# A change to a kernel

A Trainium2 kernel in Tile for eight cores. Each change is traced through the code before it is run; then its result is given, and at the end why.

## The inputs

From the reference program:

~~~python
D_MODEL = 2048
BATCH = 1
SEQ = 256
DEPTH = 1
PLE_DIM = 256
HGRN_HEADS = 8
HGRN_HEAD_DIM = 128
HGRN_WIDTH = HGRN_HEADS * HGRN_HEAD_DIM
HGRN_CHUNK = 64
MOBA_HEADS = 8
MOBA_HEAD_DIM = 128
MOBA_WIDTH = MOBA_HEADS * MOBA_HEAD_DIM
MOBA_BLOCK = 256
MOBA_TOPK = 3
MOBA_QBLOCK = 64
ROPE_THETA = 10000.0
N_GROUPS = 4
EXPERTS_PER_GROUP = 8
N_EXPERTS = N_GROUPS * EXPERTS_PER_GROUP
TOPK_IN_GROUP = 2
D_EXPERT = 512
MOE_ROW_BLOCK = 128
IN_COLS = 4 * HGRN_WIDTH + 3 * MOBA_WIDTH + 2 * D_MODEL
EPS = 1e-6
NEG_INF = -1e30
kernel_name = "hybrid_hgrn2_moba_hmoe_block"
_drawn_inputs = setup_float32
def setup_float32(seed: int = 0) -> dict:
    key = jax.random.key(0)
    ks = jax.random.split(key, 20)
    f32 = jnp.float32
    nrm = lambda k, shape, s: jax.random.normal(k, shape, f32) * s
    gain = lambda k, shape: 1.0 + 0.02 * jax.random.normal(k, shape, f32)
    return {
        "x": nrm(ks[0], (BATCH, SEQ, D_MODEL), 1.0),
        "p": nrm(ks[1], (DEPTH, BATCH, SEQ, PLE_DIM), 1.0),
        "norm_mix_g": gain(ks[2], (DEPTH, D_MODEL)),
        "w_in": nrm(ks[3], (DEPTH, D_MODEL, IN_COLS), D_MODEL ** -0.5),
        "hgrn_lb_raw": nrm(ks[4], (DEPTH + 1, HGRN_WIDTH), 0.5),
        "hgrn_norm_g": gain(ks[5], (DEPTH, HGRN_HEAD_DIM)),
        "w_up_hgrn": nrm(ks[6], (DEPTH, HGRN_WIDTH, D_MODEL), HGRN_WIDTH ** -0.5),
        "w_up_moba": nrm(ks[7], (DEPTH, MOBA_WIDTH, D_MODEL), MOBA_WIDTH ** -0.5),
        "w_out": nrm(ks[8], (DEPTH, D_MODEL, D_MODEL), D_MODEL ** -0.5),
        "norm_ffn_g": gain(ks[9], (DEPTH, D_MODEL)),
        "w_router_group": nrm(ks[10], (DEPTH, D_MODEL, N_GROUPS), D_MODEL ** -0.5),
        "w_router_expert": nrm(ks[11], (DEPTH, D_MODEL, N_EXPERTS), D_MODEL ** -0.5),
        "w_exp_gate": nrm(ks[12], (DEPTH, N_EXPERTS, D_MODEL, D_EXPERT), D_MODEL ** -0.5),
        "w_exp_up": nrm(ks[13], (DEPTH, N_EXPERTS, D_MODEL, D_EXPERT), D_MODEL ** -0.5),
        "w_exp_down": nrm(ks[14], (DEPTH, N_EXPERTS, D_EXPERT, D_MODEL), D_EXPERT ** -0.5),
        "norm_ple_g": gain(ks[15], (DEPTH, D_MODEL)),
        "w_ple_gate": nrm(ks[16], (DEPTH, D_MODEL, D_MODEL), D_MODEL ** -0.5),
        "w_ple_proj": nrm(ks[17], (DEPTH, PLE_DIM, D_MODEL), PLE_DIM ** -0.5),
        "norm_final_g": gain(ks[18], (D_MODEL,)),
    }
def setup_float32(seed=0):
    import zlib
    import numpy as np
    out = dict(_drawn_inputs(seed))
    spreads = {}
    factors = {'hgrn_norm_g': 3.319, 'norm_ple_g': 49.601, 'norm_final_g': 8.09, 'norm_ffn_g': 2.817}
    for name, (base, spread) in spreads.items():
        noise = np.random.default_rng([zlib.crc32(name.encode()), seed]).standard_normal(out[name].shape)
        drawn = base * np.exp(spread * noise) if base else spread * noise
        out[name] = __import__('jax').numpy.asarray(drawn.astype(out[name].dtype))
    for name, factor in factors.items():
        out[name] = (out[name] * factor).astype(out[name].dtype)
    return out
def setup_inputs():
    return {k: jnp.asarray(v).astype(jnp.bfloat16) for k, v in setup_float32(0).items()}
~~~

## The kernel

This version passes the check below. Parts that the changes do not touch are left out, as marked.

~~~python
import numpy as np
import ml_dtypes
from contextlib import ExitStack
import concourse.bass as bass
import concourse.tile as tile
from concourse import mybir
from concourse.libnrt import PhysicalAddress, get_dma_mask_from_physical, logical_to_physical_core_id
BF = mybir.dt.bfloat16
H16 = mybir.dt.float16
F32 = mybir.dt.float32
U8 = mybir.dt.uint8
I32 = mybir.dt.int32
A = mybir.ActivationFunctionType
O = mybir.AluOpType
AX = mybir.AxisListType
ET = mybir.EngineType
ALL8 = ("core_a", "core_b", "hbm")
GROUPS = [list(range(8))]
EPS = 1e-6
D = 2048
STEP = 32
NLE = "natural_log_exp_and_others"
EXPSET = "exp_and_others"
def input_shard_spec():
    return {
        "hgrn_lb_raw": (None, ALL8),
        "w_up_hgrn": (None, None, ALL8),
        "w_up_moba": (None, None, ALL8),
        "w_out": (None, None, ALL8),
        "norm_ffn_g": (None, ALL8),
        "w_router_group": (None, ALL8, None),
        "w_router_expert": (None, ALL8, None),
        "w_exp_gate": (None, ALL8, None, None),
        "w_exp_up": (None, ALL8, None, None),
        "w_exp_down": (None, ALL8, None, None),
        "norm_ple_g": (None, ALL8),
        "w_ple_gate": (None, None, ALL8),
        "w_ple_proj": (None, None, ALL8),
        "norm_final_g": (ALL8,),
    }
def _constants():
    p = np.arange(128)
    inv = (10000.0 ** (-np.arange(64, dtype=np.float32) / np.float32(64))).astype(np.float32)
    ang = np.arange(256, dtype=np.float32)[None, :] * inv[:, None]
    trig = np.concatenate([np.concatenate([np.cos(ang)] * 2, 0), np.concatenate([np.sin(ang)] * 2, 0)], 1)
    rot = np.zeros((128, 128))
    rot[p[:64] + 64, p[:64]] = -1.0
    rot[p[64:] - 64, p[64:]] = 1.0
    tri = (p[:, None] < p[None, :]).astype(np.float32)
    iota = np.tile(np.arange(32)[None, :], (128, 1))
    ehot = (p[:, None] // 32 == np.arange(4)[None, :]).astype(np.float32)
    b = np.concatenate([np.eye(128), tri, rot, iota, ehot, p[:, None] % 32], 1).astype(np.float32)
    m = [(p[:, None] == p[None, :])]
    for l in range(7):
        h = 1 << l
        s, t = p[:, None], p[None, :]
        m.append((s // (2 * h) == t // (2 * h)) & (s % (2 * h) < h) & (t % (2 * h) >= h))
    return trig.astype(np.float16), b.astype(ml_dtypes.bfloat16), np.concatenate(m, 1).astype(np.uint8)
def kernel(tc, ins, outs):
    nc = tc.nc
    trig, cb, cm = _constants()
    trig_d = nc.inline_tensor(trig, name="cst_trig")
    cb_d = nc.inline_tensor(cb, name="cst_bf16")
    cm_d = nc.inline_tensor(cm, name="cst_u8")
    pid = nc.partition_id()
    V, S, G, T, SP = nc.vector, nc.scalar, nc.gpsimd, nc.tensor, nc.sync
    w_in = ins["w_in"][0]
    with ExitStack() as ctx:
        ctx.enter_context(nc.allow_non_contiguous_dma("small parameter loads"))
        wp = ctx.enter_context(tc.sbuf_pool(name="wp", bufs=27))
        mp = ctx.enter_context(tc.sbuf_pool(name="mp", bufs=1))
        pp = ctx.enter_context(tc.psum_pool(name="pp", bufs=8))
        def ps(shape, dt=F32):
            return pp.tile(shape, dt, name="ps", tag="ps")
        def sb(name, shape, dt=F32, tag=None, bufs=None):
            if tag is None:
                return mp.tile(shape, dt, name=name)
            return mp.tile(shape, dt, name=name, tag=tag, bufs=bufs or 1)
        def tmp(name, shape=(128, 256), dt=F32):
            return mp.tile(list(shape), dt, name=name, tag="t1", bufs=8)
        def big(name, tag, dt, pat, **kw):
            n = 4160 if dt in (BF, H16) else 2080
            t = mp.tile([128, n], dt, name=name, tag=tag)
            return t[:, 0:n - n // 65].rearrange(pat, **kw)
        dmas = []
        def wload(srcs, shape, sub=None, into=None, grain=512):
            t = wp.tile([128] + shape, BF, name="w", tag="w") if into is None else into
            dsts = [t[:]] if sub is None else sub(t)
            for d_, s_ in zip(dsts, srcs):
                n_ = d_.shape[1]
                m_ = max(1, n_ * d_.shape[2] // grain)
                for h_ in range(m_):
                    r_ = slice(h_ * n_ // m_, (h_ + 1) * n_ // m_)
                    i_ = SP.dma_start(out=d_[:, r_], in_=s_[:, r_])
                    ahead = 6 if grain == 512 else 4
                    if len(dmas) >= ahead:
                        tc.add_manual_dep(
                            i_.ins, dmas[-ahead].ins.name,
                            mybir.DependencyInfo(mybir.DependencyClass.Sync, mybir.DependencyReason.DATA),
                            reason="pace the weight stream",
                        )
                    dmas.append(i_)
            return t
        def allgather(stream, send, recv, pat="R p f -> S p R f"):
            with tc.collective(replica_groups=GROUPS, shared_outs=[recv], sems=1, stream=stream) as cc:
                (r,) = cc.sems
                inc = cc.remote_dma_broadcast_einops(recv, send, remote_sem=r, repeat=pat)
                cc.wait_inc(r, inc, acquire=[recv])
        def to_rank0(stream, send, recv, a):
            with tc.collective(replica_groups=GROUPS, shared_outs=[recv[:, a]], sems=1, stream=stream) as cc:
                (r,) = cc.sems
                for arm in tc.SwitchCoreId([ET.Pool], n=256):
                    rank = arm.logical % 8
                    to = logical_to_physical_core_id(arm.logical - rank, arm.node_id_4, trn_type="TRN2")
                    pa, mask = PhysicalAddress.from_phys(to), get_dma_mask_from_physical(arm.pa.phys, to)
                    cc.remote_dma(recv[:, a, rank, :], send, remote_sem=r, pid=pa.pnc, routing_id=pa.rid, dma_engine_mask=mask)
                    if rank == 0:
                        n = 0
# ... lines 119 to 121 left out
                        cc.wait_inc(r, n, acquire=[recv[:, a]])
        def swap(stream, send, recv):
            with tc.collective(replica_groups=GROUPS, shared_outs=[recv], sems=1, stream=stream) as cc:
                (r,) = cc.sems
                for arm in tc.SwitchCoreId([ET.Pool], n=256):
                    rank = arm.logical % 8
                    to = logical_to_physical_core_id(arm.logical - rank + (rank ^ 1), arm.node_id_4, trn_type="TRN2")
                    pa, mask = PhysicalAddress.from_phys(to), get_dma_mask_from_physical(arm.pa.phys, to)
                    cc.remote_dma(recv, send, remote_sem=r, pid=pa.pnc, routing_id=pa.rid, dma_engine_mask=mask)
                    back = get_dma_mask_from_physical(to, arm.pa.phys)
                    cc.wait_inc(r, bin(back).count("1"), acquire=[recv])
        def kp(ap):
            return ap.rearrange("(k p) c -> p k c", p=128)
        def head_cols(base):
            return kp(w_in[:, bass.ds(pid * 128 + base, 128)])
        ctx.enter_context(tc.manual_schedule(engines={ET.PE, ET.Activation, ET.DVE, ET.SP}))
        cstb = sb("cstb", [128, 421], BF)
        S.dma_start(out=cstb[:], in_=cb_d[:, :])
        x_sb = big("x_sb", "B0", BF, "p (a d) -> p a d", a=2)
        xs = ins["x"][0].rearrange("(a p) d -> p a d", p=128)
        for a in range(2):
            SP.dma_start(out=x_sb[:, a, :], in_=xs[:, a, :])
        rows = sb("rows", [19, 128], BF)
        S.dma_start(out=rows[0:16, :], in_=ins["norm_mix_g"][0].rearrange("(k p) -> k p", p=128))
        SP.dma_start(out=rows[16:17, :], in_=ins["hgrn_norm_g"][:, :])
        SP.dma_start(out=rows[17:19, :], in_=ins["hgrn_lb_raw"][:, :])
        identb, trib, rotb = cstb[:, 0:128], cstb[:, 128:256], cstb[:, 256:384]
        iotab, ehot = cstb[:, 384:416], cstb[:, 416:420]
        own_, oth_, pair_ = pid % 2, (pid + 1) % 2, (pid // 2) * 256
        def pair_cols(base):
            return [wload([kp(w_in[kk * 1024:(kk + 1) * 1024, bass.ds(pair_ + base, 256)])], [8, 256], grain=1024) for kk in range(2)]
        w_fq = pair_cols(oth_ * 1024)
        w_vg = pair_cols(own_ * 1024 + 2048)
        cstm = sb("cstm", [128, 8, 128], U8)
        SP.dma_start(out=cstm[:], in_=cm_d[:, :].rearrange("p (l c) -> p l c", l=8))
        w_kq = pair_cols(oth_ * 1024 + 4096)
        trigf = sb("trigf", [128, 512], H16)
        SP.dma_start(out=trigf[:], in_=trig_d[:, :])
        w_mv = wload([head_cols(6144)], [16, 128], grain=1024)
        w_g = {}
        for nm, base in (("a", 7168), ("b", 9216)):
            for kk in range(2):
                w_g[nm, kk] = wload([kp(w_in[kk * 1024:(kk + 1) * 1024, bass.ds(pid * 256 + base, 256)])], [8, 256], grain=1024)
        w_uh = wload([kp(ins["w_up_hgrn"][0])], [8, 256])
        w_um = wload([kp(ins["w_up_moba"][0])], [8, 256])
        w_o = [wload([kp(ins["w_out"][0, kk * 1024:(kk + 1) * 1024, :])], [8, 256]) for kk in range(2)]
        gfin_b = sb("gfin_b", [128, 256], BF)
        wr_b = sb("wr_b", [128, 2, 36], BF)
        epsb = sb("epsb", [128, 1])
        V.memset(epsb[:], EPS)
        onesf = sb("onesf", [128, 256])
        G.memset(onesf[:], 1.0)
        onesb = sb("onesb", [128, 128], BF)
        G.memset(onesb[:], 1.0)
        identf = sb("identf", [128, 128])
        G.tensor_copy(out=identf[:], in_=identb)
        identh = sb("identh", [128, 128], H16)
        G.tensor_copy(out=identh[:], in_=identb)
        causal = sb("causal", [128, 128])
        G.tensor_scalar(out=causal[:], in0=trib, scalar1=-1e30, scalar2=None, op0=O.mult)
        acc = sb("acc", [128, 2, 128])
        G.memset(acc[:], 0.0)
        S.preload_act_table_set(NLE)
        ss0 = sb("ss0", [128, 2])
        jk = [sb("jk%d" % a, [128, D], BF, tag="B%d" % (4 + a)) for a in range(2)]
        S.activation(out=jk[0][:], in_=x_sb[:, 0, :], func=A.Square, accum_out=ss0[:, 0:1])
        pr = ps([128, 19], BF)
        T.transpose(pr[:], rows[:], identb[0:19, 0:19])
        par = sb("par", [128, 19])
        V.tensor_copy(out=par[:], in_=pr[:])
        g_mix, g_hn, lbr = par[:, 0:16], par[:, 16:17], par[:, 17:19]
        V.scalar_tensor_tensor(out=jk[1][:], in0=x_sb[:, 1, :], scalar=1.0, in1=x_sb[:, 1, :], op0=O.mult, op1=O.mult,
                               accum_out=ss0[:, 1:2])
        xh = big("xh", "B1", H16, "p (k t) -> p k t", k=16)
        xl = big("xl", "B2", H16, "p (k t) -> p k t", k=16)
        pts = []
        for k4 in range(4):
            pt = ps([128, 4, 256], BF)
            pts.append(pt)
            for k in range(4):
                for a in range(2):
                    T.transpose(pt[:, k, a * 128:(a + 1) * 128],
                                x_sb[:, a, (k4 * 4 + k) * 128:(k4 * 4 + k + 1) * 128], identb)
        rs = sb("rs", [128, 2])
        dg = tmp("dg", (128, 2, 128))
        th = sb("th", [128, 1])
        V.tensor_sub(out=th[:], in0=lbr[:, 0:1], in1=lbr[:, 1:2])
        V.tensor_scalar(out=th[:], in0=th[:], scalar1=-80.0, scalar2=None, op0=O.max)
        for k4 in range(4):
            for k in range(4):
                kt = k4 * 4 + k
                S.activation(out=xh[:, kt, :], in_=pts[k4][:, k, :], func=A.Copy, scale=g_mix[:, kt:kt + 1])
            if k4 == 0:
                S.activation(out=rs[:], in_=ss0[:], func=A.Ln, scale=1.0 / D, bias=epsb[:, 0:1])
                S.activation(out=rs[:], in_=rs[:], func=A.Exp, scale=-0.5)
                S.activation(out=th[:], in_=th[:], func=A.Exp, scale=-1.0)
            for k in range(4):
                kt = k4 * 4 + k
                V.scalar_tensor_tensor(out=xl[:, kt, :], in0=pts[k4][:, k, :], scalar=g_mix[:, kt:kt + 1],
                                       in1=xh[:, kt, :], op0=O.mult, op1=O.subtract)
            if k4 == 0:
                for a in range(2):
                    V.tensor_scalar(out=dg[:, a, :], in0=identf[:], scalar1=rs[:, a:a + 1], scalar2=None, op0=O.mult)
        rows2 = sb("rows2", [4, 128], BF)
        S.dma_start(out=rows2[0:2, :], in_=ins["norm_ple_g"][0].rearrange("(k p) -> k p", p=128))
        S.dma_start(out=rows2[2:4, :], in_=ins["norm_ffn_g"][0].rearrange("(k p) -> k p", p=128))
        gffn_b = sb("gffn_b", [128, 256], BF)
        grow = sb("grow", [1, 512], BF)
        S.dma_start(out=grow[:, 0:256], in_=ins["norm_ffn_g"][:, :])
        S.dma_start(out=grow[:, 256:512], in_=ins["norm_final_g"][:].rearrange("(a d) -> a d", a=1))
        S.dma_start(out=wr_b[:, :, 0:4], in_=kp(ins["w_router_group"][0]))
        S.dma_start(out=wr_b[:, :, 4:36], in_=kp(ins["w_router_expert"][0]))
        xo = sb("xo", [128, 2, 256], BF)
        G.tensor_copy(out=xo[:], in_=x_sb[:, :, bass.ds(pid * 256, 256)])
        S.preload_act_table_set(EXPSET)
        lb = sb("lb", [128, 1])
        V.tensor_scalar(out=lb[:], in0=th[:], scalar1=1.0, scalar2=None, op0=O.add)
        V.reciprocal(out=lb[:], in_=lb[:])
        hA = sb("hA", [128, 1])
        V.tensor_scalar(out=hA[:], in0=lb[:], scalar1=-0.5, scalar2=0.5, op0=O.mult, op1=O.add)
        hB = sb("hB", [128, 1])
        V.tensor_scalar(out=hB[:], in0=lb[:], scalar1=0.5, scalar2=0.5, op0=O.mult, op1=O.add)
        gn = sb("gn", [128, 1])
        V.tensor_scalar(out=gn[:], in0=g_hn, scalar1=0.5, scalar2=None, op0=O.mult)
        def projT(w, two):
            p_ = ps([128, 256])
            for kt in range(16):
                T.matmul(p_[:], lhsT=w(kt), rhs=xh[:, kt, :], start=kt == 0, stop=kt == 15 and not two)
                if two:
                    T.matmul(p_[:], lhsT=w(kt), rhs=xl[:, kt, :], start=False, stop=kt == 15)
            return p_
        def pair_proj(w, two, blocks=(0, 1), p_=None, mid=None):
            p_ = ps([128, 512]) if p_ is None else p_
            for kt in range(16):
                for b in blocks:
                    w_ = w[kt // 8][:, kt % 8, b * 128:(b + 1) * 128]
                    o_, first, last = p_[:, b * 256:(b + 1) * 256], kt == 0 and b == blocks[0], kt == 15 and b == blocks[-1]
                    T.matmul(o_, lhsT=w_, rhs=xh[:, kt, :], start=first, stop=last and not two)
                    if two:
                        T.matmul(o_, lhsT=w_, rhs=xl[:, kt, :], start=False, stop=last)
                if kt == 7 and mid is not None:
                    mid()
            return p_
        prb = ps([128, 256])
        p_fq = pair_proj(w_fq, False, mid=lambda: T.matmul(prb[:], lhsT=onesf[:, 0:128], rhs=dg[:].rearrange("p a t -> p (a t)"),
                                                           start=True, stop=True))
        rsB = sb("rsB", [128, 256])
        V.tensor_copy(out=rsB[:], in_=prb[:])
        cosR = sb("cosR", [128, 256], tag="cosR")
        sinR = sb("sinR", [128, 256])
        G.tensor_mul(out=cosR[:], in0=trigf[:, 0:256], in1=rsB[:])
        G.tensor_mul(out=sinR[:], in0=trigf[:, 256:512], in1=rsB[:])
        def flat(t):
            return t[:].rearrange("p k t -> p (k t)")
        def mine(t):
            return flat(t)[:, bass.ds(own_ * 256, 256)]
        def theirs(t):
            return flat(t)[:, bass.ds(oth_ * 256, 256)]
        def share(stream, p_, both, recv):
            z = tmp("z_" + stream)
            V.tensor_mul(out=z[:], in0=p_[:, bass.ds(oth_ * 256, 256)], in1=rsB[:])
            swap(stream, z[:], recv[:])
            V.tensor_mul(out=mine(both), in0=p_[:, bass.ds(own_ * 256, 256)], in1=rsB[:])
        z_fq = sb("z_fq", [128, 2, 256], tag="Ta")
        r_fq = sb("r_fq", [128, 256], tag="sndM0")
        share("fq", p_fq, z_fq, r_fq)
        def gate_z(p_, name):
            z = tmp(name)
            V.tensor_mul(out=z[:], in0=p_[:], in1=rsB[:])
            return z
        def tanh_half(z, name, out=None):
            t_ = tmp(name) if out is None else out
            S.activation(out=t_[:] if out is None else out, in_=z, func=A.Tanh, scale=0.5)
            return t_
        t_fq = sb("t_fq", [128, 2, 256], tag="x1")
        S.activation(out=mine(t_fq), in_=mine(z_fq), func=A.Tanh, scale=0.5)
        S.activation(out=theirs(t_fq), in_=r_fq[:], func=A.Tanh, scale=0.5)
        V.tensor_copy(out=theirs(z_fq), in_=r_fq[:])
        zq = z_fq[:, 1, :]
        fg = tmp("fg")
        V.tensor_scalar(out=fg[:], in0=t_fq[:, 0, :], scalar1=hA[:, 0:1], scalar2=hB[:, 0:1], op0=O.mult, op1=O.add)
        V.tensor_scalar(out=fg[:], in0=fg[:], scalar1=1e-19, scalar2=None, op0=O.max)
        kk_ = sb("kk", [128, 256], tag="kk")
        V.tensor_scalar(out=kk_[:], in0=fg[:], scalar1=-1.0, scalar2=1.0, op0=O.mult, op1=O.add)
        kk16 = sb("kk16", [128, 256], H16)
        G.tensor_copy(out=kk16[:], in_=kk_[:])
        q2 = sb("q2", [128, 256], tag="q2")
        V.scalar_tensor_tensor(out=q2[:], in0=t_fq[:, 1, :], scalar=1.0, in1=zq, op0=O.add, op1=O.mult)
        q16 = sb("q16", [128, 256], H16)
        G.tensor_copy(out=q16[:], in_=q2[:])
        S.preload_act_table_set(NLE)
        lf = tmp("lf")
        S.activation(out=lf[:], in_=fg[:], func=A.Ln)
        bb = sb("bb", [128, 256], tag="bb")
        V.tensor_tensor_scan(out=bb[:], data0=onesf[:], data1=lf[:], initial=0.0, op0=O.mult, op1=O.add)
        p_vg = pair_proj(w_vg, True)
        z_vg = sb("z_vg", [128, 2, 256], tag="Tb")
        dd = big("dd", "B0", F32, "p (l t) -> p l t", l=8)
        qd = sb("qd", [128, 8, 256], H16, tag="B5")
        kd = sb("kd", [128, 8, 256], H16, tag="B4")
        r_vg = sb("r_vg", [128, 256], tag="sndM1")
        share("vg", p_vg, z_vg, r_vg)
        for l in range(8):
            h = 1 << l
            nb = 256 // (2 * h)
            b3 = bb[:].rearrange("p (n s h) -> p n s h", s=2, h=h)
            d3 = dd[:, l, :].rearrange("p (n s h) -> p n s h", s=2, h=h)
            ref = b3[:, :, 0, h - 1:h].to_broadcast([128, nb, h])
            V.tensor_sub(out=d3[:, :, 0, :], in0=ref, in1=b3[:, :, 0, :])
            V.tensor_sub(out=d3[:, :, 1, :], in0=b3[:, :, 1, :], in1=ref)
            S.activation(out=dd[:, l, :], in_=dd[:, l, :], func=A.Exp)
            G.tensor_mul(out=kd[:, l, :], in0=dd[:, l, :], in1=kk_[:])
            if l in (4, 7):
                ls = slice(0, 4) if l == 4 else slice(4, 8)
                V.tensor_mul(out=qd[:, ls, :], in0=dd[:, ls, :], in1=q2[:].unsqueeze(1).to_broadcast([128, 4, 256]))
        def level(l):
            p_s = ps([128, 2, 128])
            for i in range(2):
                sl = slice(i * 128, (i + 1) * 128)
                if l < 0:
                    T.matmul(p_s[:, i, :], lhsT=kk16[:, sl], rhs=q16[:, sl], start=True, stop=True)
                else:
                    T.matmul(p_s[:, i, :], lhsT=kd[:, l, sl], rhs=qd[:, l, sl], start=True, stop=True)
            V.copy_predicated(out=acc[:], mask=cstm[:, l + 1:l + 2, :].to_broadcast([128, 2, 128]), data=p_s[:])
        def gate_proj(nm, j, two):
            return projT(lambda kt: w_g[nm, kt // 8][:, kt % 8, j * 128:(j + 1) * 128], two)
        p_kq = pair_proj(w_kq, False, (0,))
        level(-1)
        pair_proj(w_kq, False, (1,), p_kq)
        kr = sb("kr", [128, 512], H16)
        for b in range(2):
            S.activation(out=kr[:, b * 256:(b + 1) * 256], in_=p_kq[:, b * 256:(b + 1) * 256], func=A.Copy)
        p_mv = ps([128, 2, 128])
        for a in range(2):
            for kt in range(16):
                T.matmul(p_mv[:, a, :], lhsT=xh[:, kt, a * 128:(a + 1) * 128], rhs=w_mv[:, kt, :], start=kt == 0, stop=kt == 15)
        vm = sb("vm", [128, 2, 128], H16)
        for a in range(2):
            S.activation(out=vm[:, a, :], in_=p_mv[:, a, :], func=A.Copy, scale=rs[:, a:a + 1])
        gt = {"b": sb("gate_b", [128, 2, 256], tag="Ta")}
        p_gb0 = gate_proj("b", 0, False)
        p_r = ps([128, 512])
        T.matmul(p_r[:], lhsT=rotb, rhs=kr[:], start=True, stop=True)
        kq = sb("kq", [128, 2, 256], H16)
        skq = sb("skq", [128, 256], H16)
        def rope(who, out):
            ra, rb = tmp("ra"), tmp("rb")
            V.tensor_mul(out=ra[:], in0=p_kq[:, bass.ds(who * 256, 256)], in1=cosR[:])
            V.tensor_mul(out=rb[:], in0=p_r[:, bass.ds(who * 256, 256)], in1=sinR[:])
            V.tensor_add(out=out, in0=ra[:], in1=rb[:])
        rope(oth_, skq[:])
        r_kq = sb("r_kq", [128, 256], H16, tag="jk2")
        swap("kq", skq[:], r_kq[:])
        for l in range(0, 4):
            level(l)
        V.tensor_copy(out=theirs(z_vg), in_=r_vg[:])
        V.tensor_mul(out=gt["b"][:, 0, :], in0=p_gb0[:], in1=rsB[:])
        p_vh = ps([128, 2, 128])
        for a in range(2):
            T.transpose(p_vh[:, a, :], z_vg[:, 0, a * 128:(a + 1) * 128], identf[:])
        vh = sb("vh", [128, 2, 128], tag="vh")
        S.activation(out=vh[:], in_=p_vh[:], func=A.Copy)
        zog = z_vg[:, 1, :]
        og3 = sb("og3", [128, 256])
        V.tensor_scalar(out=og3[:], in0=zog, scalar1=-80.0, scalar2=None, op0=O.max)
        S.activation(out=og3[:], in_=og3[:], func=A.Exp, scale=-1.0)
        S.activation(out=og3[:], in_=og3[:], func=A.Ln, bias=onesf[:, 0:1])
        S.activation(out=og3[:], in_=og3[:], func=A.Exp, scale=-1.0)
        p_gb1 = gate_proj("b", 1, False)
        p_s7 = ps([128, 128])
        for l in range(4, 7):
            level(l)
        T.matmul(p_s7[:], lhsT=kd[:, 7, 0:128], rhs=qd[:, 7, 128:256], start=True, stop=True)
        V.scalar_tensor_tensor(out=og3[:], in0=og3[:], scalar=gn[:, 0:1], in1=zog, op0=O.mult, op1=O.mult)
        sc01 = sb("sc01", [128, 128])
        S.activation(out=sc01[:], in_=p_s7[:], func=A.Copy)
        rope(own_, mine(kq))
        V.tensor_copy(out=theirs(kq), in_=r_kq[:])
        p_o = ps([128, 256])
        T.matmul(p_o[:, 0:128], lhsT=vh[:, 0, :], rhs=acc[:, 0, :], start=True, stop=True)
        T.matmul(p_o[:, 128:256], lhsT=vh[:, 0, :], rhs=sc01[:], start=True, stop=False)
        T.matmul(p_o[:, 128:256], lhsT=vh[:, 1, :], rhs=acc[:, 1, :], start=False, stop=True)
        osq = tmp("osq")
        S.activation(out=osq[:], in_=p_o[:], func=A.Square)
        V.tensor_mul(out=gt["b"][:, 1, :], in0=p_gb1[:], in1=rsB[:])
        p_m = ps([128, 256])
        T.matmul(p_m[:], lhsT=onesf[:, 0:128], rhs=osq[:], start=True, stop=True)
        rso = tmp("rso")
        S.activation(out=rso[:], in_=p_m[:], func=A.Ln, scale=0.25 / 128.0, bias=epsb[:, 0:1])
        S.activation(out=rso[:], in_=rso[:], func=A.Exp, scale=-0.5)
        S.preload_act_table_set(EXPSET)
        V.tensor_mul(out=rso[:], in0=rso[:], in1=og3[:])
        oh = tmp("oh")
        V.tensor_mul(out=oh[:], in0=p_o[:], in1=rso[:])
        def hilo(send, src):
            V.tensor_copy(out=send[:, 0:256], in_=src)
            V.tensor_sub(out=send[:, 256:512], in0=src, in1=send[:, 0:256])
        sndH = sb("sndH", [128, 512], H16)
        evH = big("evH", "B3", H16, "p (r f) -> p r f", r=8)
        hilo(sndH, oh[:])
        allgather("e1h", sndH[:], evH)
        scale = 128.0 ** -0.5
        P_ = [sb("P0", [128, 128], H16), sb("P1", [128, 256], H16)]
        p_sc = []
        for a in range(2):
            n = 128 * (a + 1)
            p_s = ps([128, n])
            T.matmul(p_s[:], lhsT=kq[:, 1, a * 128:(a + 1) * 128], rhs=kq[:, 0, 0:n], start=True, stop=True)
            p_sc.append(p_s)
        p_ga0 = gate_proj("a", 0, True)
        for a in range(2):
            n = 128 * (a + 1)
            p_s = p_sc[a]
            sm = tmp("sm%d" % a)
            if a == 1:
                S.activation(out=sm[:, 0:128], in_=p_s[:, 0:128], func=A.Copy)
            V.tensor_add(out=sm[:, n - 128:n], in0=p_s[:, n - 128:n], in1=causal[:])
            mx = sb("mx%d" % a, [128, 1])
            V.reduce_max(out=mx[:], in_=sm[:, 0:n], axis=AX.X)
            V.tensor_scalar(out=mx[:], in0=mx[:], scalar1=-scale, scalar2=None, op0=O.mult)
            sumv = sb("sum%d" % a, [128, 1])
            S.activation(out=sm[:, 0:n], in_=sm[:, 0:n], func=A.Exp, scale=scale, bias=mx[:, 0:1], accum_out=sumv[:])
            V.reciprocal(out=sumv[:], in_=sumv[:])
            V.tensor_scalar(out=P_[a][:], in0=sm[:, 0:n], scalar1=sumv[:, 0:1], scalar2=None, op0=O.mult)
        S.activation(out=gt["b"][:], in_=gt["b"][:], func=A.Tanh, scale=0.5)
        gt["a"] = sb("gate_a", [128, 2, 256], tag="Tb")
        tanh_half(gate_z(p_ga0, "gz")[:], "", out=gt["a"][:, 0, :])
        p_t = ps([128, 3, 128], H16)
        T.transpose(p_t[:, 0, :], P_[0][:], identh[:])
        T.transpose(p_t[:, 1, :], P_[1][:, 0:128], identh[:])
        T.transpose(p_t[:, 2, :], P_[1][:, 128:256], identh[:])
        PT = sb("PT", [128, 3, 128], H16)
        V.tensor_copy(out=PT[:], in_=p_t[:])
        p_om = ps([128, 256])
        T.matmul(p_om[:, 0:128], lhsT=vm[:, 0, :], rhs=PT[:, 0, :], start=True, stop=True)
        T.matmul(p_om[:, 128:256], lhsT=vm[:, 0, :], rhs=PT[:, 1, :], start=True, stop=False)
        T.matmul(p_om[:, 128:256], lhsT=vm[:, 1, :], rhs=PT[:, 2, :], start=False, stop=True)
        sndA = sb("sndA", [128, 256], H16)
        evA = sb("evA", [128, 8, 256], H16, tag="B4")
        V.tensor_copy(out=sndA[:], in_=p_om[:])
        allgather("e1a", sndA[:], evA[:])
        def up_h(j):
            p_ = ps([128, 256])
            for r in range(8):
                for i in range(2):
                    T.matmul(p_[:], lhsT=w_uh[:, r, j * 128:(j + 1) * 128], rhs=evH[:, r, i * 256:(i + 1) * 256],
                             start=r == 0 and i == 0, stop=r == 7 and i == 1)
            return p_
        def gated(nm, j, p_):
            m_ = tmp("m" + nm)
            V.scalar_tensor_tensor(out=m_[:], in0=gt[nm][:, j, :], scalar=1.0, in1=p_[:], op0=O.add, op1=O.mult)
            return m_
        def up_m(j):
            p_ = ps([128, 256])
            for r in range(8):
                T.matmul(p_[:], lhsT=w_um[:, r, j * 128:(j + 1) * 128], rhs=evA[:, r, :], start=r == 0, stop=r == 7)
            return p_
        sndM = [sb("sndM%d" % j, [128, 512], H16, tag="sndM%d" % j) for j in range(2)]
        evM = []
        def merge(j, ma, p_):
            m_ = gated("b", j, p_)
            V.tensor_add(out=m_[:], in0=m_[:], in1=ma[:])
            hilo(sndM[j], m_[:])
            evM.append(big("evM%d" % j, "B%d" % j, H16, "p (r f) -> p r f", r=8))
            allgather("e2%d" % j, sndM[j][:], evM[j])
# ... lines 487 to 496 left out
        V.tensor_copy(out=par2[:], in_=pr2[:])
        g_ple, g_ffn = par2[:, 0:2], par2[:, 2:4]
        V.tensor_scalar(out=g_ple, in0=g_ple, scalar1=1.0 / 32.0, scalar2=None, op0=O.mult)
        p_gr = ps([128, 512])
        T.matmul(p_gr[:], lhsT=onesb[0:1, :], rhs=grow[:], start=True, stop=True)
        V.tensor_scalar(out=gfin_b[:], in0=p_gr[:, 256:512], scalar1=1.0 / 16.0, scalar2=None, op0=O.mult)
        V.tensor_copy(out=gffn_b[:], in_=p_gr[:, 0:256])
# ... lines 504 to 509 left out
        def x1_mm(j, a, rs_):
            for r in rs_:
                kt = 2 * r + j
                for i in range(2):
                    T.matmul(p_x[a][:], lhsT=evM[j][:, r, i * 256 + a * 128:i * 256 + (a + 1) * 128],
                             rhs=w_o[kt // 8][:, kt % 8, :], start=j == 0 and r == 0 and i == 0,
                             stop=j == 1 and r == 7 and i == 1)
# ... lines 517 to 521 left out
        def x1_out(a):
            V.scalar_tensor_tensor(out=x1[:, a, :], in0=p_x[a][:], scalar=0.5, in1=xo[:, a, :], op0=O.mult, op1=O.add)
            S.activation(out=jk2[:], in_=x1[:, a, :], func=A.Square, accum_out=lgs[:, a, 36:37])
            p_xt = ps([128, 2, 128])
            for j in range(2):
                T.transpose(p_xt[:, j, :], x1[:, a, j * 128:(j + 1) * 128], identf[:])
            V.tensor_copy(out=x1T[:, :, a * 128:(a + 1) * 128], in_=p_xt[:])
        def logits(a):
            for j in range(2):
                T.matmul(p_l[a][:], lhsT=x1T[:, j, a * 128:(a + 1) * 128], rhs=wr[:, j, :], start=j == 0, stop=j == 1)
            V.tensor_copy(out=lgs[:, a, 0:36], in_=p_l[a][:])
# ... lines 533 to 545 left out
        V.tensor_mul(out=x1g[:].rearrange("p (a c) -> p a c", a=2), in0=x1[:], in1=gffn_b[:].unsqueeze(1).to_broadcast([128, 2, 256]))
        lg = sb("lg", [128, 2, 40])
        V.tensor_reduce(out=lg[:].rearrange("p a f -> p (a f)"), in_=evL[:].rearrange("p r f -> p f r"), axis=AX.X, op=O.add)
        rs2 = sb("rs2", [128, 2, 1])
        S.activation(out=rs2[:], in_=lg[:, :, 36:37], func=A.Ln, scale=1.0 / D, bias=epsb[:, 0:1])
        S.activation(out=rs2[:], in_=rs2[:], func=A.Exp, scale=-0.5)
        gmx = sb("gmx", [128, 2, 1])
        V.reduce_max(out=gmx[:], in_=lg[:, :, 0:4], axis=AX.X)
        goh = sb("goh", [128, 2, 4])
        V.tensor_tensor(out=goh[:], in0=lg[:, :, 0:4], in1=gmx[:].to_broadcast([128, 2, 4]), op=O.is_equal)
        V.tensor_scalar(out=goh[:], in0=goh[:], scalar1=1e30, scalar2=-1e30, op0=O.mult, op1=O.add)
# ... lines 557 to 565 left out
        V.tensor_tensor(out=selb[:], in0=em[:], in1=m8[:, :, 1:2].to_broadcast([128, 2, 32]), op=O.is_ge)
# ... lines 567 to 571 left out
        V.tensor_scalar(out=sel[:], in0=selb[:], scalar1=-512.0, scalar2=512.0, op0=O.mult, op1=O.add)
        pos = sb("pos", [128, 2, 32], BF)
        V.tensor_add(out=pos[:], in0=sel[:], in1=p_c[:])
# ... lines 575 to 577 left out
        def choose(chosen, pos_):
            for h in range(2):
                for a in range(2):
                    es = slice(16 * h, 16 * h + 16)
                    V.tensor_tensor(out=chosen[:, a, :].rearrange("p (e s) -> p e s", e=32)[:, es, :],
                                    in0=iotab.unsqueeze(1).to_broadcast([128, 16, 32]),
                                    in1=pos_[:, a, es].unsqueeze(2).to_broadcast([128, 16, 32]), op=O.is_equal)
        choose(selm, pos)
        def alltoall(stream, send, recv):
            with tc.collective(replica_groups=GROUPS, shared_outs=[recv], sems=1, stream=stream) as cc:
                (r_,) = cc.sems
                inc = cc.remote_dma_broadcast_einops(recv, send, remote_sem=r_, rearrange="R p S f -> S p R f")
                cc.wait_inc(r_, inc, acquire=[recv])
# ... lines 591 to 609 left out
        V.reduce_max(out=most[:], in_=p_n[:], axis=AX.X)
        most_i = sb("most_i", [128, 1], I32)
        V.tensor_copy(out=most_i[:], in_=most[:])
        gd = sb("gd", [128, 2, 4])
        V.tensor_sub(out=gd[:], in0=lg[:, :, 0:4], in1=gmx[:].to_broadcast([128, 2, 4]))
        V.tensor_mul(out=gd[:], in0=gd[:], in1=rs2[:].to_broadcast([128, 2, 4]))
# ... lines 616 to 620 left out
        V.tensor_copy(out=own[:, :, 0:4], in_=em[:, :, bass.ds(pid * 4, 4)])
        V.tensor_copy(out=own[:, :, 4:5], in_=m8[:, :, 1:2])
        V.tensor_sub(out=own[:], in0=own[:], in1=m8[:, :, 0:1].to_broadcast([128, 2, 5]))
        V.tensor_mul(out=own[:], in0=own[:], in1=rs2[:].to_broadcast([128, 2, 5]))
        eo = sb("eo", [128, 2, 5])
        S.activation(out=eo[:], in_=own[:], func=A.Exp)
        S.preload_act_table_set(EXPSET)
        den = sb("den", [128, 2, 1])
        V.scalar_tensor_tensor(out=den[:], in0=eo[:, :, 4:5], scalar=1.0, in1=gsum[:], op0=O.add, op1=O.mult)
        V.reciprocal(out=den[:], in_=den[:])
        inf5 = sb("inf5", [128, 2, 5])
        V.tensor_mul(out=inf5[:, :, 0:4], in0=eo[:, :, 0:4], in1=den[:].to_broadcast([128, 2, 4]))
        V.tensor_copy(out=inf5[:, :, 4:5], in_=rs2[:])
        selmf = sb("selmf", [128, 2, 128], tag="cosR")
        G.tensor_copy(out=selmf[:], in_=selm[:, :, bass.ds(pid * 128, 128)])
        ev6 = mp.tile([128, 2, 8, 130], F32, name="ev6", tag="B3")
# ... lines 637 to 645 left out
        for kq_ in range(4):
            ch = {}
            for e in range(4):
                for nm, w_ in (("g", wg_d), ("u", wu_d)):
                    n_ = kq_ * 8 + 2 * e + (nm == "u")
                    ch[nm, e] = wload([w_[e, kq_ * 512:(kq_ + 1) * 512, :].rearrange("(k p) f -> p k f", p=128)], [4, 512],
                                      into=spare.get(n_))
            for k in range(4):
                kt = kq_ * 4 + k
                for nm, p_ in (("g", p_gate), ("u", p_up)):
                    for e in range(4):
                        T.matmul(p_[32 * e:32 * e + 32, :], lhsT=xg[:, kt // 2, kt % 2, 32 * e:32 * e + 32], rhs=ch[nm, e][:, k, :],
                                 start=kt == 0, stop=kt == 15, tile_position=(0, 32 * e))
            if kq_ == 0:
                p_i = ps([128, 5])
                for a in range(2):
                    T.matmul(p_i[:], lhsT=selmf[:, a, :], rhs=inf5[:, a, :], start=a == 0, stop=a == 1)
        def slot_scales(p_):
            slot = sb("slot", [128, 5], tag="slot")
            V.tensor_copy(out=slot[:], in_=p_[:])
            rs_s = slot[:, 4:5]
            wtmp = sb("wtmp", [128, 4], tag="wtmp")
            V.tensor_mul(out=wtmp[:], in0=slot[:, 0:4], in1=ehot)
            ws = sb("ws", [128, 1], tag="ws")
            V.reduce_sum(out=ws[:], in_=wtmp[:], axis=AX.X)
# ... lines 671 to 673 left out
            V.tensor_scalar(out=wsr[:], in0=ws[:], scalar1=rs_s, scalar2=hrs[:, 0:1], op0=O.mult, op1=O.mult)
            return hrs, wsr
        def glu(p_gate, p_up, scales, tg, actT):
            hrs, wsr = scales
            S.activation(out=tg, in_=p_gate[:], func=A.Tanh, scale=hrs[:, 0:1])
            V.scalar_tensor_tensor(out=tg, in0=tg, scalar=1.0, in1=p_gate[:], op0=O.add, op1=O.mult)
            act = sb("act", [128, 512], BF, tag="kk")
            V.scalar_tensor_tensor(out=act[:], in0=p_up[:], scalar=wsr[:, 0:1], in1=tg, op0=O.mult, op1=O.mult)
            p_at = ps([128, 4, 128], BF)
            for k in range(4):
                T.transpose(p_at[:, k, :], act[:, k * 128:(k + 1) * 128], identb)
            V.tensor_copy(out=actT[:], in_=p_at[:])
        scales = slot_scales(p_i)
        actT = sb("actT", [128, 4, 128], BF, tag="q2")
        glu(p_gate, p_up, scales, sb("tg", [128, 1024], F32, tag="B5")[:, 0:512], actT)
        expand = sb("expand", [32, 32, 32], BF, tag="B5")
        G.tensor_copy(out=expand[:], in_=identb[0:32, 0:32].unsqueeze(2).to_broadcast([32, 32, 32]))
        slot_i = sb("slot_i", [128, 1])
        G.tensor_copy(out=slot_i[:], in_=cstb[:, 420:421])
        selT2 = big("selT", "B0", BF, "p (r t) -> p r t", r=16)
        selT = selT2[:, 0:8, :]
        def slots_T(pos_, dst):
            p_pt2 = ps([32, 256], BF)
            for a in range(2):
                T.transpose(p_pt2[:, a * 128:(a + 1) * 128], pos_[:, a, :], identb)
            posT = sb("posT", [32, 256], BF, tag="posT")
            V.tensor_copy(out=posT[:], in_=p_pt2[:])
            for r in range(8):
                p_r = ps([128, 256])
                T.matmul(p_r[:], lhsT=expand[:, 4 * r:4 * r + 4, :].rearrange("k e s -> k (e s)"), rhs=posT[:], start=True, stop=True)
                V.tensor_scalar(out=dst[:, r, :], in0=p_r[:], scalar1=slot_i[:, 0:1], scalar2=None, op0=O.is_equal)
        slots_T(pos, selT)
        most_r = nc.values_load(most_i[0:1, 0:1], engines=[ET.PE, ET.Activation, ET.DVE, ET.Pool], min_val=0, max_val=256)
        def further(rd):
            with tc.If(most_r > STEP * rd):
# ... lines 709 to 715 left out
                gather("o3", chosen, send, recv[:])
                chosen_f = sb("chosen_f", [128, 2, 128], tag="cosR")
                G.tensor_copy(out=chosen_f[:], in_=chosen[:, :, bass.ds(pid * 128, 128)])
                p_ = ps([128, 5])
                for a in range(2):
                    T.matmul(p_[:], lhsT=chosen_f[:, a, :], rhs=inf5[:, a, :], start=a == 0, stop=a == 1)
                scales = slot_scales(p_)
                def load(src):
                    w = mp.tile([128, 512], BF, name="w1", tag="t1", bufs=8)
                    G.dma_start(out=w[:], in_=src)
                    return w
                pg, pu = ps([128, 512]), ps([128, 512])
                for kt in range(16):
                    for d_, p_ in ((wg_d, pg), (wu_d, pu)):
                        for e in range(4):
                            w = load(d_[e, kt * 128:(kt + 1) * 128, :])
                            T.matmul(p_[32 * e:32 * e + 32, :], lhsT=recv[:, kt // 2, kt % 2, 32 * e:32 * e + 32], rhs=w[:],
                                     start=kt == 0, stop=kt == 15, tile_position=(0, 32 * e))
                aT = sb("aT", [128, 4, 128], BF, tag="sndM0")
                glu(pg, pu, scales, sb("tg2", [128, 512], tag="Ta")[:], aT)
# ... lines 736 to 778 left out
        SP.dma_start(out=p_sb[:], in_=ins["p"][0, 0].rearrange("(a p) d -> p a d", p=128))
        w_pg.append(wload([kp(ins["w_ple_gate"][0, 1024:2048, :])], [8, 256]))
        for d_ in dmas[-4:]:
            tc.add_manual_dep(d_.ins, y_last.ins.name,
# ... lines 783 to 801 left out
        def keep_busy(n):
            p_w = ps([128, 256])
            for _ in range(n):
                T.matmul(p_w[:], lhsT=identb, rhs=selT[:, 0, :], start=True, stop=True)
# ... lines 806 to 828 left out
        V.tensor_copy(out=pT[:], in_=p_pt[:])
# ... lines 830 to 834 left out
        S.activation(out=hpp[:], in_=p_pp[:], func=A.Copy, scale=0.5)
# ... lines 836 to 841 left out
        V.tensor_scalar(out=ss2[:, 0:2], in0=p_ss[:], scalar1=1.0 / D, scalar2=EPS / 8.0, op0=O.mult, op1=O.add)
# ... lines 843 to 854 left out
        V.tensor_reduce(out=u2[:], in_=evS[:, :, 0:2].rearrange("p r f -> p f r"), axis=AX.X, op=O.add)
# ... lines 856 to 874 left out
        def scaled(a, rf):
            d3 = ev6[:, a, :, 0:128].bitcast(BF)
            o3 = ot[a][:].rearrange("p (r c) -> p r c", r=8)
            for h in range(2):
                r_ = slice(4 * h, 4 * h + 4)
                V.tensor_scalar(out=o3[:, r_, 0:168], in0=d3[:, r_, 0:168], scalar1=rf, scalar2=None, op0=O.mult)
                S.activation(out=o3[:, r_, 168:256], in_=d3[:, r_, 168:256], func=A.Copy, scale=rf)
                SP.dma_start(out=od[:, a, h * 1024:(h + 1) * 1024], in_=ot[a][:, h * 1024:(h + 1) * 1024])
        uf = [sb("uf%d" % a, [128, 1]) for a in range(2)]
        rf1 = sb("rf1", [128, 1])
        V.tensor_reduce(out=uf[0][:], in_=ev6[:, 0, :, 128:130], axis=AX.XY, op=O.add)
        def other():
            V.tensor_reduce(out=uf[1][:], in_=ev6[:, 1, :, 128:130], axis=AX.XY, op=O.add)
            S.activation(out=rf1[:], in_=uf[1][:], func=A.Ln)
            S.activation(out=rf1[:], in_=rf1[:], func=A.Exp, scale=-0.5, bias=l16[:, 0:1])
# ... lines 890 to 893 left out
~~~

## The check

Each version is built for the chip and then run in the instruction-level simulator with its race detector on. The run must end, and the outputs must be finite and agree with the reference within bounds. A version can fail by a data race, a semaphore race, a deadlock, NaN or inf, wrong values, a read of memory that it has not written, or a refusal by the build. The simulator fills memory that was never written with NaN and refuses most reads of bytes that still belong to an earlier tile. Tile gives a tile its slot at its first write; tiles of one tag take their slots in the order in which the code first writes them, while other ready work may be reordered; a deadlock over slots is found when the kernel is built.

## Change 1, to the kernel above

~~~diff
--- before.py
+++ after.py
@@ -1,5 +1,4 @@
 import numpy as np
-import ml_dtypes
 from contextlib import ExitStack
 import concourse.bass as bass
 import concourse.tile as tile
@@ -38,30 +37,13 @@
         "w_ple_proj": (None, None, ALL8),
         "norm_final_g": (ALL8,),
     }
-def _constants():
-    p = np.arange(128)
+def _trig():
     inv = (10000.0 ** (-np.arange(64, dtype=np.float32) / np.float32(64))).astype(np.float32)
     ang = np.arange(256, dtype=np.float32)[None, :] * inv[:, None]
-    trig = np.concatenate([np.concatenate([np.cos(ang)] * 2, 0), np.concatenate([np.sin(ang)] * 2, 0)], 1)
-    rot = np.zeros((128, 128))
-    rot[p[:64] + 64, p[:64]] = -1.0
-    rot[p[64:] - 64, p[64:]] = 1.0
-    tri = (p[:, None] < p[None, :]).astype(np.float32)
-    iota = np.tile(np.arange(32)[None, :], (128, 1))
-    ehot = (p[:, None] // 32 == np.arange(4)[None, :]).astype(np.float32)
-    b = np.concatenate([np.eye(128), tri, rot, iota, ehot, p[:, None] % 32], 1).astype(np.float32)
-    m = [(p[:, None] == p[None, :])]
-    for l in range(7):
-        h = 1 << l
-        s, t = p[:, None], p[None, :]
-        m.append((s // (2 * h) == t // (2 * h)) & (s % (2 * h) < h) & (t % (2 * h) >= h))
-    return trig.astype(np.float16), b.astype(ml_dtypes.bfloat16), np.concatenate(m, 1).astype(np.uint8)
+    return np.concatenate([np.cos(ang), np.sin(ang)], 1).astype(np.float16)
 def kernel(tc, ins, outs):
     nc = tc.nc
-    trig, cb, cm = _constants()
-    trig_d = nc.inline_tensor(trig, name="cst_trig")
-    cb_d = nc.inline_tensor(cb, name="cst_bf16")
-    cm_d = nc.inline_tensor(cm, name="cst_u8")
+    trig_d = nc.inline_tensor(_trig(), name="cst_trig")
     pid = nc.partition_id()
     V, S, G, T, SP = nc.vector, nc.scalar, nc.gpsimd, nc.tensor, nc.sync
     w_in = ins["w_in"][0]
@@ -132,11 +114,7 @@
                     cc.wait_inc(r, bin(back).count("1"), acquire=[recv])
         def kp(ap):
             return ap.rearrange("(k p) c -> p k c", p=128)
-        def head_cols(base):
-            return kp(w_in[:, bass.ds(pid * 128 + base, 128)])
         ctx.enter_context(tc.manual_schedule(engines={ET.PE, ET.Activation, ET.DVE, ET.SP}))
-        cstb = sb("cstb", [128, 421], BF)
-        S.dma_start(out=cstb[:], in_=cb_d[:, :])
         x_sb = big("x_sb", "B0", BF, "p (a d) -> p a d", a=2)
         xs = ins["x"][0].rearrange("(a p) d -> p a d", p=128)
         for a in range(2):
@@ -145,19 +123,43 @@
         S.dma_start(out=rows[0:16, :], in_=ins["norm_mix_g"][0].rearrange("(k p) -> k p", p=128))
         SP.dma_start(out=rows[16:17, :], in_=ins["hgrn_norm_g"][:, :])
         SP.dma_start(out=rows[17:19, :], in_=ins["hgrn_lb_raw"][:, :])
-        identb, trib, rotb = cstb[:, 0:128], cstb[:, 128:256], cstb[:, 256:384]
-        iotab, ehot = cstb[:, 384:416], cstb[:, 416:420]
+        diff = sb("diff", [128, 128], I32, tag="t1", bufs=8)
+        G.iota(diff[:], pattern=[[1, 128]], base=0, channel_multiplier=-1)
+        identb_, trib_, rotb_ = (sb(nm, [128, 128], BF) for nm in ("identb", "trib", "rotb"))
+        V.tensor_scalar(out=identb_[:], in0=diff[:], scalar1=0.0, scalar2=None, op0=O.is_equal)
+        V.tensor_scalar(out=trib_[:], in0=diff[:], scalar1=0.0, scalar2=None, op0=O.is_gt)
+        identb, trib, rotb = identb_[:], trib_[:], rotb_[:]
+        srow, tcol = (sb(nm, [128, 128], I32, tag="t1", bufs=8) for nm in ("srow", "tcol"))
+        G.iota(srow[:], pattern=[[0, 128]], base=0, channel_multiplier=1)
+        G.iota(tcol[:], pattern=[[1, 128]], base=0, channel_multiplier=0)
+        iota_ = sb("iota_", [128, 32], BF)
+        V.tensor_copy(out=iota_[:], in_=tcol[:, 0:32])
+        iotab = iota_[:]
+        slot_i32 = sb("slot_i32", [128, 1], I32)
+        V.tensor_scalar(out=slot_i32[:], in0=srow[:, 0:1], scalar1=31, scalar2=None, op0=O.bitwise_and)
+        slot_i = sb("slot_i", [128, 1])
+        V.tensor_copy(out=slot_i[:], in_=slot_i32[:])
+        xbits = sb("xbits", [128, 128], I32, tag="t1", bufs=8)
+        V.tensor_tensor(out=xbits[:], in0=srow[:], in1=tcol[:], op=O.bitwise_xor)
+        xf = sb("xf", [128, 128], tag="t1", bufs=8)
+        V.tensor_mul(out=xf[:], in0=xbits[:], in1=trib)
+        V.tensor_scalar(out=xbits[:], in0=xf[:].bitcast(I32), scalar1=23, scalar2=None, op0=O.logical_shift_right)
+        cstm = sb("cstm", [128, 8, 128], U8)
+        V.tensor_copy(out=cstm[:, 0, :], in_=identb)
+        for l in range(7):
+            V.tensor_scalar(out=cstm[:, l + 1, :], in0=xbits[:], scalar1=127.0 + l, scalar2=None, op0=O.is_equal)
+        neg = sb("neg", [128, 128], BF, tag="t1", bufs=8)
+        V.tensor_scalar(out=neg[:], in0=diff[:], scalar1=-64.0, scalar2=None, op0=O.is_equal)
+        V.scalar_tensor_tensor(out=rotb, in0=diff[:], scalar=64.0, in1=neg[:], op0=O.is_equal, op1=O.subtract)
         own_, oth_, pair_ = pid % 2, (pid + 1) % 2, (pid // 2) * 256
         def pair_cols(base):
             return [wload([kp(w_in[kk * 1024:(kk + 1) * 1024, bass.ds(pair_ + base, 256)])], [8, 256], grain=1024) for kk in range(2)]
         w_fq = pair_cols(oth_ * 1024)
         w_vg = pair_cols(own_ * 1024 + 2048)
-        cstm = sb("cstm", [128, 8, 128], U8)
-        SP.dma_start(out=cstm[:], in_=cm_d[:, :].rearrange("p (l c) -> p l c", l=8))
         w_kq = pair_cols(oth_ * 1024 + 4096)
-        trigf = sb("trigf", [128, 512], H16)
+        trigf = sb("trigf", [64, 512], H16)
         SP.dma_start(out=trigf[:], in_=trig_d[:, :])
-        w_mv = wload([head_cols(6144)], [16, 128], grain=1024)
+        w_mv = wload([kp(w_in[bass.ds(own_ * 1024, 1024), bass.ds(pair_ + 6144, 256)])], [8, 256], grain=1024)
         w_g = {}
         for nm, base in (("a", 7168), ("b", 9216)):
             for kk in range(2):
@@ -177,6 +179,12 @@
         G.tensor_copy(out=identf[:], in_=identb)
         identh = sb("identh", [128, 128], H16)
         G.tensor_copy(out=identh[:], in_=identb)
+        ehot_ = sb("ehot", [128, 4], BF)
+        G.affine_select(out=ehot_[:], in_=onesb[:, 0:4], pattern=[[-32, 4]], compare_op=O.is_ge, fill=0.0, base=0, channel_multiplier=1)
+        G.affine_select(out=ehot_[:], in_=ehot_[:], pattern=[[32, 4]], compare_op=O.is_ge, fill=0.0, base=31, channel_multiplier=-1)
+        ehot = ehot_[:]
+        twice = sb("twice", [64, 2, 64], H16)
+        G.tensor_copy(out=twice[:], in_=identb[0:64, 0:64].unsqueeze(1).to_broadcast([64, 2, 64]))
         causal = sb("causal", [128, 128])
         G.tensor_scalar(out=causal[:], in0=trib, scalar1=-1e30, scalar2=None, op0=O.mult)
         acc = sb("acc", [128, 2, 128])
@@ -269,8 +277,6 @@
         V.tensor_copy(out=rsB[:], in_=prb[:])
         cosR = sb("cosR", [128, 256], tag="cosR")
         sinR = sb("sinR", [128, 256])
-        G.tensor_mul(out=cosR[:], in0=trigf[:, 0:256], in1=rsB[:])
-        G.tensor_mul(out=sinR[:], in0=trigf[:, 256:512], in1=rsB[:])
         def flat(t):
             return t[:].rearrange("p k t -> p (k t)")
         def mine(t):
@@ -315,6 +321,8 @@
         bb = sb("bb", [128, 256], tag="bb")
         V.tensor_tensor_scan(out=bb[:], data0=onesf[:], data1=lf[:], initial=0.0, op0=O.mult, op1=O.add)
         p_vg = pair_proj(w_vg, True)
+        p_tr = ps([128, 512])
+        T.matmul(p_tr[:], lhsT=twice[:].rearrange("k a m -> k (a m)"), rhs=trigf[:], start=True, stop=True)
         z_vg = sb("z_vg", [128, 2, 256], tag="Tb")
         dd = big("dd", "B0", F32, "p (l t) -> p l t", l=8)
         qd = sb("qd", [128, 8, 256], H16, tag="B5")
@@ -345,19 +353,28 @@
             V.copy_predicated(out=acc[:], mask=cstm[:, l + 1:l + 2, :].to_broadcast([128, 2, 128]), data=p_s[:])
         def gate_proj(nm, j, two):
             return projT(lambda kt: w_g[nm, kt // 8][:, kt % 8, j * 128:(j + 1) * 128], two)
+        V.tensor_mul(out=cosR[:], in0=p_tr[:, 0:256], in1=rsB[:])
+        V.tensor_mul(out=sinR[:], in0=p_tr[:, 256:512], in1=rsB[:])
         p_kq = pair_proj(w_kq, False, (0,))
         level(-1)
         pair_proj(w_kq, False, (1,), p_kq)
         kr = sb("kr", [128, 512], H16)
         for b in range(2):
             S.activation(out=kr[:, b * 256:(b + 1) * 256], in_=p_kq[:, b * 256:(b + 1) * 256], func=A.Copy)
-        p_mv = ps([128, 2, 128])
-        for a in range(2):
-            for kt in range(16):
-                T.matmul(p_mv[:, a, :], lhsT=xh[:, kt, a * 128:(a + 1) * 128], rhs=w_mv[:, kt, :], start=kt == 0, stop=kt == 15)
+        p_mv = ps([128, 2, 256])
+        for a in range(2):
+            for k in range(8):
+                T.matmul(p_mv[:, a, :], lhsT=xh[:, bass.ds(own_ * 8 + k, 1), a * 128:(a + 1) * 128].rearrange("p k t -> p (k t)"),
+                         rhs=w_mv[:, k, :], start=a == 0 and k == 0, stop=a == 1 and k == 7)
+        smv = sb("smv", [128, 2, 128], tag="q2b")
+        for a in range(2):
+            S.activation(out=smv[:, a, :], in_=p_mv[:, a, bass.ds(oth_ * 128, 128)], func=A.Copy, scale=rs[:, a:a + 1])
+        r_mv = sb("r_mv", [128, 2, 128], tag="vh")
+        swap("mv", smv[:].rearrange("p a c -> p (a c)"), r_mv[:].rearrange("p a c -> p (a c)"))
+        omv = sb("omv", [128, 2, 128], tag="omv")
+        for a in range(2):
+            S.activation(out=omv[:, a, :], in_=p_mv[:, a, bass.ds(own_ * 128, 128)], func=A.Copy, scale=rs[:, a:a + 1])
         vm = sb("vm", [128, 2, 128], H16)
-        for a in range(2):
-            S.activation(out=vm[:, a, :], in_=p_mv[:, a, :], func=A.Copy, scale=rs[:, a:a + 1])
         gt = {"b": sb("gate_b", [128, 2, 256], tag="Ta")}
         p_gb0 = gate_proj("b", 0, False)
         p_r = ps([128, 512])
@@ -379,7 +396,7 @@
         p_vh = ps([128, 2, 128])
         for a in range(2):
             T.transpose(p_vh[:, a, :], z_vg[:, 0, a * 128:(a + 1) * 128], identf[:])
-        vh = sb("vh", [128, 2, 128], tag="vh")
+        vh = sb("vh", [128, 2, 128])
         S.activation(out=vh[:], in_=p_vh[:], func=A.Copy)
         zog = z_vg[:, 1, :]
         og3 = sb("og3", [128, 256])
@@ -421,6 +438,7 @@
         hilo(sndH, oh[:])
         allgather("e1h", sndH[:], evH)
         scale = 128.0 ** -0.5
+        V.tensor_add(out=vm[:], in0=omv[:], in1=r_mv[:])
         P_ = [sb("P0", [128, 128], H16), sb("P1", [128, 256], H16)]
         p_sc = []
         for a in range(2):
@@ -688,8 +706,6 @@
         glu(p_gate, p_up, scales, sb("tg", [128, 1024], F32, tag="B5")[:, 0:512], actT)
         expand = sb("expand", [32, 32, 32], BF, tag="B5")
         G.tensor_copy(out=expand[:], in_=identb[0:32, 0:32].unsqueeze(2).to_broadcast([32, 32, 32]))
-        slot_i = sb("slot_i", [128, 1])
-        G.tensor_copy(out=slot_i[:], in_=cstb[:, 420:421])
         selT2 = big("selT", "B0", BF, "p (r t) -> p r t", r=16)
         selT = selT2[:, 0:8, :]
         def slots_T(pos_, dst):
~~~

### Trace

1. Hunks in order.
 - Constants: host tables `cst_bf16` and `cst_u8` go; the trig table shrinks to [64,512].
 - Builders: `diff`, `srow`, `tcol`, `xbits`, `xf`, `neg` (tag "t1") produce `identb`, `trib`, `rotb`, `iota_`, `slot_i` and `cstm`.
 - `w_mv` becomes [8,256], half of K for two heads.
 - `ehot_` and `twice` come from Pool.
 - `cosR`/`sinR` move to DVE behind a new PSUM tile `p_tr`.
 - `p_mv` becomes [128,2,256]. `smv` (tag "q2b"), `r_mv` (tag "vh"), `omv` (tag "omv") and stream "mv" are new.
 - `vh` loses `tag="vh"`.
 - `vm` is written by a DVE add after `allgather("e1h", ...)`.
 - The late `slot_i` is removed.

2. Are the matrices equal to the old ones? `diff[p,j]` = j − p. Identity is diff 0; `trib` is diff > 0, the old p < j. Old `rot` has −1 at row c+64, column c, which is diff −64, and +1 at diff 64. `(diff == 64) - neg` gives those. `iota_` reads `tcol[:, 0:32]`, values 0 to 31. `slot_i` is p & 31, the old p % 32. All match.

3. Are the masks right? For s=0, t=1: xor 1, float 1.0, bits shifted by 23 give 127, so l=0. For s=5, t=6: xor 3, exponent 128, so l=1: the old test has both in block 1 of size 4, s%4=1 < 2, t%4=2 ≥ 2. For s=0, t=127: exponent 133, l=6. Where s ≥ t, `trib` zeroes the product and the exponent is 0, matching no l. Integers stay below 2^24, so the fp32 ALU is exact; the Trainium skill says logical shifts act on raw bits. `xbits` is rewritten only after `xf` has read it, both on DVE. `cstm[:, 0, :]` gets the identity. Values hold.

4. Does "t1" stall? Six new tiles plus `dg` make seven of eight slots. The six new tiles' last readers are early DVE instructions (`rotb` is the last), independent of later tiles. `xf` and `neg` take 512 and 256 bytes in a 1024-byte slot. No stall.

5. `ehot_`: p − 32e ≥ 0, then 31 − p + 32e ≥ 0, so e = p // 32. Pool reads SBUF only. `twice` is [64,2,64], so output row m picks trig row m % 64, as the doubled table did. `p_tr` is 512 fp32 columns, one bank. Its two reads are now on DVE; Pool had to be abandoned there because it cannot touch PSUM. `trigf` and `twice` are written before the matmul, and `cosR`/`sinR` before the first `rope`.

6. Does `p_tr` exhaust the eight PSUM slots? Its readers follow the `qd` loop on DVE and need only `bb`, `rsB` and prior work. `p_kq` and the level(-1) tile still find slots beside `p_vg` and `p_tr`. No cycle from here.

7. `p_mv` accumulation: only a=0, k=0 has start. That clears the bank's bits; a=0 then fills columns 0 to 255 over k=0..7. At a=1, k=0 columns 256 to 511 have clear bits and are overwritten, then added to. Stop comes at a=1, k=7. Correct, and 512 columns fit a bank.

8. Indices of the split: on odd cores own_=1, weights come from rows 1024 to 2047 and `xh` chunks 8 to 15; on even cores rows 0 to 1023 and chunks 0 to 7. Columns `pair_ + 6144` hold the pair's heads; block `oth_` is sent, block `own_` kept. Each core ends with both K halves of its own head after the add, both scaled by `rs`. The PE takes a register offset in `lhsT`; the middle dim has length 1, so the merge is of one run of 128. No printed rule forbids it.

9. `w_mv` has the same 4096 bytes per partition and two DMA pieces (8·256/1024 = 2). The slot count is unchanged.

10. Which slot does `vh` get now? `sb` without a tag calls `mp.tile(shape, dt, name=name)`, in a pool with `bufs=1`. A tile without a tag takes its name as its tag, and tiles of one tag share the slots. The name here is "vh". `r_mv` is created as `sb("r_mv", [128, 2, 128], tag="vh")`, with bufs 1. So both sit under tag "vh" with one slot, unless an explicit `name` does not serve as the default tag; the helper has no other variable that would.

11. Follow that slot. `r_mv` is written first, by `swap("mv", ...)`. `vh` is first written by `S.activation(out=vh[:], in_=p_vh[:], ...)`, so that write must wait for `r_mv` to be released, after its last reader: `V.tensor_add(out=vm[:], in0=omv[:], in1=r_mv[:])`.

12. Can that add run before `vh` is written? DVE is in the `manual_schedule` engines, so its stream keeps code order. The add stands behind `hilo(sndH, oh[:])`. `oh` is `V.tensor_mul(out=oh[:], in0=p_o[:], in1=rso[:])`; `p_o` comes from `T.matmul(p_o[:, 0:128], lhsT=vh[:, 0, :], ...)`, which reads `vh`. The chain is: `vh` write → release of `r_mv` → DVE add → `oh` → `p_o` → `vh` write. That is a closed cycle. In the old code nothing earlier is printed under "vh", and `vh` alone held the slot to the end of `p_o`. Buffers count does not help: `bufs` is 1 and the shapes are equal.

13. Is the removed tag perhaps proof of separate slots? Repeated tiles elsewhere carry explicit tags equal to their names ("slot", "posT"), which are merely redundant under name-as-tag; they do not settle it. The stated default favours sharing.

14. Remaining places. `smv` is fp32 [128,256] flat, as are the receive bytes; `omv` is read after its write. `vm` is written before the `p_om` matmuls read it. Growth: about 0.3 KiB of constants net, 2 KiB for `smv` and `omv`; the total cannot be formed with lines left out. `slot_i` is defined before `slots_T`. `ehot` is defined before `slot_scales`, which is partly left out; likewise `further`, `gather`, `rsqrt16` and `to_rank0`.

15. Weighing: arithmetic, masks, accumulation and operands hold. The one fault is the shared tag "vh", certain on every schedule if the name is the default tag, and met at the build. The remaining doubt is whether an untagged named tile has a slot of its own, in which case nothing else printed fails. The forecast is a slot deadlock found while building.

Verdict before the run: it deadlocks (chance of passing: 34 in 100).

### Result

The version deadlocked.

~~~text
concourse.bass_interp.DeadlockException: Deadlock detected!
Tile evM1_2957 (needed by I-2959, InstRemoteDMABroadcastHostgenTriggerAnt from kernel.py::87) is waiting for a slot of tag 'B1' of pool 'mp' (bufs=1); all of that tag's slots are held by xh_239.
Tile vh_2693 (needed by I-2694, InstActivation from kernel.py::400) is waiting for a slot of tag 'vh' (without tag= or offset=, a tile's tag is its name) of pool 'mp' (bufs=1); all of that tag's slots are held by r_mv_1607.
Tile xg_3106 (needed by I-3124, InstRemoteDMABroadcastHostgenTriggerAnt from kernel.py::605) is waiting for a slot of tag 'B4' of pool 'mp' (bufs=1); all of that tag's slots are held by evA_2840.
Tile w_3337 (needed by I-3338, InstDMACopy from kernel.py::76) is waiting for a slot of tag 'w' (without tag= or offset=, a tile's tag is its name) of pool 'wp' (bufs=27); all of that tag's slots are held by w_176, w_179, w_188, w_193, w_198, w_203, w_3165, w_3170, w_3175, w_3180, w_3185, w_3190, w_3195, w_3200, w_3240, w_3245, w_3250, w_3255, w_3260, w_3265, w_3270, w_3275, w_3312, w_3317, w_3322, w_3327, w_3332.
If the tiles on a line above must be live at the same time, raise bufs= for their tag or give some of them another tag.
Core 0, ins I-2697, InstActivation from kernel.py::404 deadlocked waiting for instruction I-2694, InstActivation from kernel.py::400 to start in instruction I-2697
Core 0, ins I-2698, InstActivation from kernel.py::405 deadlocked waiting for instruction I-2697, InstActivation from kernel.py::404 to complete in instruction I-2698
Core 0, ins I-2699, InstActivation from kernel.py::406 deadlocked waiting for instruction I-2698, InstActivation from kernel.py::405 to complete in instruction I-2699
Core 0, ins I-2731, InstTensorScalarPtr from kernel.py::412 deadlocked waiting for instruction I-2699, InstActivation from kernel.py::406 to complete in instruction I-2731
[cut]
~~~

## Trying a fix

Steps 10 to 12 already found this fault. In the message it is vh_2693, needed by I-2694 at line 400, waiting for the single 'vh' slot that r_mv_1607 holds. `r_mv` needs another slot until the late add; "sndM0" is free then and costs no space.

~~~diff
--- before.py
+++ after.py
@@ -370,5 +370,5 @@
         for a in range(2):
             S.activation(out=smv[:, a, :], in_=p_mv[:, a, bass.ds(oth_ * 128, 128)], func=A.Copy, scale=rs[:, a:a + 1])
-        r_mv = sb("r_mv", [128, 2, 128], tag="vh")
+        r_mv = sb("r_mv", [128, 2, 128], tag="sndM0")
         swap("mv", smv[:].rearrange("p a c -> p (a c)"), r_mv[:].rearrange("p a c -> p (a c)"))
         omv = sb("omv", [128, 2, 128], tag="omv")
~~~

`r_fq` leaves "sndM0" after the copy into `theirs(z_fq)`, before `r_mv` arrives. The next printed user, `sndM[0]`, is written in `merge`, after the `vm` add has read `r_mv`. Each tile takes 1024 bytes, so the total does not grow, and `vh` no longer waits for that add. The other slot waits likely follow from the stalled stream. The new masks, the split sum and left-out users of the tag remain untested risks, which weigh little. Chance of passing: 85 in 100.

The patched version passed the check.

The run confirms that moving `r_mv` alone clears the deadlock, and that the waits on 'B1', 'B4' and 'w' followed from it; the patched version was not run on a chip. The patch cures the fault and gives up no part of the change. Each printed tile under "sndM0" does take 1024 bytes. Another way, not run, is to put the `vm` add ahead of the `vh` write in the code and, in DVE order, ahead of every instruction that waits for that write or for an Activation instruction behind it. The first such DVE instruction printed is the `V.scalar_tensor_tensor` that rewrites `og3`, which the message shows waiting at line 412.

## Why change 1 failed

The rule that decides the case comes from the message itself: without `tag=` or `offset=`, a tile's tag is its name. Dropping `tag="vh"` from a tile named "vh" therefore left it under the same tag. Before the change no printed line put another tile under "vh".

On a chip. The build stops while the instructions are being ordered, so no program exists and nothing reaches a chip.

The trace in hindsight. The forecast was right, and step 12 decided it. The result settles the doubt of steps 10, 13 and 15, whether the name is the default tag. The phrase "Buffers count does not help" in step 12 is true of the code as written, where `bufs` is 1; a higher `bufs` is one of the two remedies that the message offers. Step 6 is borne out: the message as printed lists no wait for a PSUM slot, and the patched version keeps `p_tr`. Step 14 names `rsqrt16`, which no printed line contains.

To carry over. When a change gives a new tile an existing tag and drops that tag from the old tile, check whether the old tile's name is that same tag. If it is, the two share its slots, and with one slot the build deadlocks where the first tile's last reader depends on the second tile.
